# A change to a kernel

A Trainium2 kernel in raw Bass. Each change is traced through the code before it is run; then its result is given, and at the end why.

## The inputs

From the reference program:

~~~python
D_MODEL = 1024
BATCH = 1
SEQ = 512
DEPTH = 1
D_MIX = 1024
GDN_HEADS = 4
GDN_HEAD_DIM = 128
GDN_WIDTH = 512
GDN_CONV = 4
GDN_CHUNK = 64
DSA_HEADS = 4
DSA_HEAD_DIM = 64
DSA_WIDTH = 256
DSA_Q_RANK = 256
DSA_KV_RANK = 128
IDX_HEADS = 4
IDX_DIM = 64
DSA_TOPK_MAX = 256
Q_BLOCK = 128
CONV_CH = 256
CONV_WIDTH = 31
MEM_LEN = 256
XA_HEADS = 4
XA_HEAD_DIM = 128
XA_WIDTH = 512
D_FF = 4 * D_MODEL
EPS = 1e-6
IN_SPLITS = (3 * GDN_WIDTH, GDN_WIDTH, GDN_HEADS, GDN_HEADS,
             DSA_Q_RANK, DSA_KV_RANK, IDX_DIM, IDX_HEADS, 2 * CONV_CH)
N_IN = 3 * GDN_WIDTH + GDN_WIDTH + 2 * GDN_HEADS + DSA_Q_RANK + DSA_KV_RANK + IDX_DIM + IDX_HEADS + 2 * CONV_CH
CHUNK = 64
CONV_WIDTH_2 = D_MODEL
CONV_GROUPS = 16
CONV_K = 3
LRU_WIDTH = D_MODEL
LRU_HEADS = 16
LRU_HEAD_DIM = LRU_WIDTH // LRU_HEADS
LRU_CONV_K = 4
LRU_C = 8.0
D_FF_2 = ((-(-8 * D_MODEL // 3)) + 255) // 256 * 256
RMS_EPS = 1e-6
IN_TOTAL = sum(IN_WIDTHS)
_drawn_inputs = setup_inputs
def setup_inputs(seed=0):
    out = dict(first_inputs(seed))
    for name, value in second_inputs(seed + 1).items():
        if name != "x":
            out[name + "_2"] = value
    return out
def setup_inputs(seed=0):
    import zlib
    import numpy as np
    out = dict(_drawn_inputs(seed))
    spreads = {}
    factors = {'norm_mix': 2.742,
     'gdn_norm': 5.854,
     'dsa_q_norm': 8.0,
     'dsa_k_norm': 8.0,
     'conv_dw_b': 3.782,
     'conv_ln_g': 7.198,
     'conv_ln_b': 6.812,
     'norm_mem': 8.0,
     'norm_cross': 8.0,
     'xa_q_norm': 8.0,
     'xa_k_norm': 8.0,
     'norm_mlp': 2.82,
     'ln1_g_2': 3.825,
     'conv_b_b_2': 12.574,
     'lru_ba_2': 64.0,
     'lru_bx_2': 49.001,
     'gate_bias_2': 8.0,
     'ln2_g_2': 21.993}
    for name, (base, spread) in spreads.items():
        noise = np.random.default_rng([zlib.crc32(name.encode()), seed]).standard_normal(out[name].shape)
        drawn = base * np.exp(spread * noise) if base else spread * noise
        out[name] = __import__('jax').numpy.asarray(drawn.astype(out[name].dtype))
    for name, factor in factors.items():
        out[name] = (out[name] * factor).astype(out[name].dtype)
    return out
~~~

## The kernel

This version passes the check below. Parts that the changes do not touch are left out, as marked.

~~~python
from contextlib import ExitStack
import concourse.bass as bass
from concourse import mybir
P = 128
T = 512
D = 1024
KT = D // P
MEM = 256
TT = T // P
HEADS = 4
EPS = 1e-6
BLK = 8
PANEL = BLK * P
# ... lines 14 to 19 stand in the diff
TOPK = 128
MASKED = -3.0e38
TAKEN = -3.3e38
MT1, MTH = 24, 16
# ... lines 24 to 70 left out
FRONT_AT, TURN_AT, LEFT = {}, {}, {}
# ... lines 72 to 79 left out
TURNS = {1: ("vt1", 1, 8), 4: ("vt2", 2, 8), 7: ("vt3", 3, 8),
# ... lines 81 to 89 left out
class Count:
# ... lines 91 to 95 left out
    def leave(self, times):
        assert self.n == self.per, (self.n, self.per)
        self.base += times * self.per
        self.i, self.n = None, 0
    def at(self, k=0):
        v = self.base + self.n + k
        return v if self.i is None else self.i * self.per + v
    def step(self, k=1):
        self.n += k
        return self.at()
class Chain:
    def __init__(self, engine, sem):
        self.e, self.sem, self.c = engine, sem, Count()
    def __call__(self, ins):
        ins.then_inc(self.sem, 1)
        self.e.wait_ge(self.sem, self.c.step())
# ... lines 112 to 114 left out
def plan_memory(nc, ctx):
    k = Plan()
    top = [0]
    def sb(name, cols, dt=F32, at=None):
        cols = -(-cols // 8) * 8
        if at is None:
            at = top[0]
            top[0] += cols * 4
        return nc.alloc_sbuf_tensor_at(name, [P, cols], dt, offset=at), at + cols * 4
    base = (nc.sbuf_base + 63) // 64 * 64
    top[0] = base
    k.raw, _ = sb("raw", RAW * PANEL)
    k.w_lo, _ = sb("w_lo", SPLIT * PANEL, F32R)
    k.w_hi, _ = sb("w_hi", SPLIT * PANEL, F32R)
    k.x, a = sb("x", KT * T)
    k.g_at, b = sb("g_at", HEADS * T, at=a - KT * T * 4)
    k.g_b, _ = sb("g_b", 4 * T, at=b)
    k.g_o, _ = sb("g_o", HEADS * T, at=b)
    k.d_qi, b = sb("d_qi", 2 * T, at=b)
    k.const, _ = sb("const", NCONST)
    k.vec, _ = sb("vec", NVEC)
    k.eps, _ = sb("eps", 4)
    k.rstd, a = sb("rstd", T)
    k.d_rk, _ = sb("d_rk", T, at=a - T * 4)
    k.d_at, _ = sb("d_at", 4 * P, at=a - T * 4)
    k.sqacc, a = sb("sqacc", T)
    k.d_ki, _ = sb("d_ki", T, at=a - T * 4)
    k.sq, sq_end = sb("sq", 2 * T)
    k.g_sq, _ = sb("g_sq", 2 * T, at=sq_end - 2 * T * 4)
    k.g_p, _ = sb("g_p", 2 * T, at=sq_end - 2 * T * 4)
    k.tok, _ = sb("tok", NTOK)
    top[0] += (192 - top[0]) % 512
    h0 = top[0]
    k.h_hi, _ = sb("h_hi", KT * T, F32R)
    k.h_lo, _ = sb("h_lo", KT * T, F32R)
    r0 = top[0]
    l0 = h0 + KT * T * 4
    k.limit = nc.sbuf_usable_end
    k.x_rows, _ = sb("x_rows", KT * T, at=l0)
    k.y_hi, _ = sb("y_hi", KT * T, F32R, at=h0)
    k.y_lo, _ = sb("y_lo", KT * T, F32R, at=l0)
    k.g_vn, b = sb("g_vn", 4 * P, at=h0)
    k.g_s, b = sb("g_s", 4 * P, at=b)
    k.qkv, a = sb("qkv", 12 * T, at=r0)
    k.g_qk, a = sb("g_qk", HEADS * T, at=a)
    k.d_relu, _ = sb("d_relu", HEADS * T, at=a)
# ... lines 161 to 168 left out
    k.d_pt, _ = sb("d_pt", 2 * T, at=a)
    k.c_y, a = sb("c_y", 2 * (PAD + T), at=a)
    k.c_acc, a = sb("c_acc", 2 * T, at=a)
    k.c_t, _ = sb("c_t", 2 * T, at=a)
# ... lines 173 to 176 left out
    k.small_w, a = sb("small_w", 2 * 512 + P + 64, at=a)
    assert a <= k.limit, (a, k.limit)
    k.d_v, _ = sb("d_v", 2 * T, at=p0 + REST * T * 4)
# ... lines 180 to 185 stand in the diff
    k.m_rows, b = sb("m_rows", 2 * D, at=b)
    k.n_hi, b = sb("n_hi", KT * T, F32R, at=r0)
    k.n_lo, b = sb("n_lo", KT * T, F32R, at=b)
# ... lines 189 to 195 left out
    k.u_hi, b = sb("u_hi", MTH * T, F32R, at=r0)
    k.u_lo, b = sb("u_lo", MTH * T, F32R, at=b)
    k.u_t, b = sb("u_t", 4 * T, at=b)
    assert b <= k.limit
    k.ya_hi, b = sb("ya_hi", KT * T, F32R, at=r0)
# ... lines 201 to 203 left out
    k.mg_hi, _ = sb("mg_hi", KT * T, F32R, at=b)
    k.mg_lo, _ = sb("mg_lo", KT * T, F32R, at=b + KT * T * 4)
    k.gates, b = sb("gates", 2 * KT * T, at=b)
    k.ub_hi, _ = sb("ub_hi", T, F32R, at=sq_end - 2 * T * 4)
    k.ub_lo, _ = sb("ub_lo", T, F32R, at=sq_end - T * 4)
    k.s_t, b = sb("s_t", 9 * T, at=b)
    assert b <= k.limit, (b, k.limit)
    k.f_hi, b = sb("f_hi", FFN * T, F32R, at=r0)
    k.f_lo, b = sb("f_lo", FFN * T, F32R, at=b)
    k.f_t, b = sb("f_t", 4 * T, at=b)
# ... lines 214 to 216 left out
def signals(nc, ctx, k):
    def sem(name):
        return ctx.enter_context(nc.semaphore(name))
# ... lines 220 to 224 left out
    k.s_ld_m_rows = sem("ld_m_rows")
    k.s_ld_vec = sem("ld_vec")
    k.s_ld_small = sem("ld_small")
    k.s_split_done = sem("split_done")
    k.s_weights_hi = sem("weights_hi")
# ... lines 230 to 321 left out
    k.s_apt_mm = sem("apt_mm")
    k.s_apt_copied = sem("apt_copied")
    k.s_av_mm = sem("av_mm")
# ... lines 325 to 334 stand in the diff
    k.s_s2_gl = sem("s2_gl")
    k.s_s2_gsq = sem("s2_gsq")
    k.s_s2_gt = sem("s2_gt")
# ... lines 338 to 349 left out
    k.s_s2_ya = sem("s2_ya")
    k.s_s2_ya_hi = sem("s2_ya_hi")
    k.s_s2_free = sem("s2_free")
# ... lines 353 to 366 stand in the diff
          ("panels_b", 17, [PANEL] * 4),
          ("down", 8, [(b - a) * P for a, b in zip(DOWN_CUTS, DOWN_CUTS[1:])])]
class Panels(Count):
    def landed(self):
        v = 16 * ((self.base + self.n) // RAW) + 16
        return v if self.i is None else self.i * (16 * (self.per // RAW)) + v
    def unsplit(self, w=PANEL):
        at = (self.base + self.n) % RAW * PANEL
        return slice(at, at + w)
    def slot(self, w=PANEL):
        at = (self.base + self.n) % SPLIT * PANEL
        return slice(at, at + w)
def col(k, name, j=0, rows=slice(0, P)):
    at = VEC[name][0] + j
# ... lines 381 to 385 left out
def til(buf, j, n=1, w=T):
    return buf[:, j * w:(j + n) * w]
def rtil(buf, j, w=T):
    return buf[:, bass.ds(j * w, w)]
def sync_program(nc, k, d):
    e = nc.sync
    e.dma_start(k.vec[:, 0:NVEC], d.vec).then_inc(k.s_ld_vec, 16)
    for n in range(2):
        h = KT // 2
# ... lines 395 to 411 stand in the diff
                at += w
                pan.step()
            pan.leave(times)
def stream_array(d, name):
    return {"panels_a": d.panels_a, "mix": d.mix, "panels_b": d.panels_b, "down": d.down}[name]
def gpsimd_program(nc, k):
    e = nc.gpsimd
    TTn = e.tensor_tensor
    one = k.eps[:, 2:3]
    e.sem_inc(k.s_split_done, RAW)
    e.wait_ge(k.s_zeroed, 1)
    for m in range(KT):
        e.wait_ge(k.s_fed_hi, KT + m + 1)
        TTn(til(k.h_lo, m), til(k.x, m), til(k.h_hi, m).bitcast(F32), ALU.subtract).then_inc(k.s_fed_lo, 1)
    e.wait_ge(k.s_split_done, RAW + LEAD)
    pan = Panels(LEAD)
    def split():
        raw, hi, lo = k.raw[:, pan.unsplit()], k.w_hi[:, pan.slot()], k.w_lo[:, pan.slot()]
        e.wait_ge(k.landed[pan.n % RAW], pan.landed())
        e.wait_ge(k.s_panel_used, pan.at(1))
        TTn(hi, raw, one.broadcast_to([P, PANEL]), ALU.mult).then_inc(k.s_weights_hi, 1)
        e.wait_ge(k.s_weights_hi, pan.at(1))
        TTn(lo, raw, hi.bitcast(F32), ALU.subtract).then_inc(k.s_split_done, 1)
        pan.step()
# ... lines 436 to 453 left out
    first = FRONT_AT["q0"] + SPLIT + 1
    early = 8 + len(FRONT_AT)
    for p in range(LEAD, early):
        split()
        if p >= first:
            conv_add(p - first)
    for u in range(UNITS):
        masked(u)
        if early - first + u < CONV_TAPS:
            conv_add(early - first + u)
# ... lines 464 to 468 left out
class Acc:
# ... lines 470 to 474 left out
    def leave(self, times):
        for c in self.c:
            c.leave(times)
    def take(self, e, b):
        e.wait_ge(self.k.acc_free[b], self.c[b].step())
        return self.k.ps[b]
def tensor_program(nc, k):
    e = nc.tensor
    pan, acc = Panels(), Acc(k)
    e.sem_inc(k.s_panel_used, SPLIT)
# ... lines 485 to 488 left out
    def products(out, w_at, wn, a_hi, a_lo, first, last):
        for n, (w, a) in enumerate(((k.w_hi, a_hi), (k.w_hi, a_lo), (k.w_lo, a_hi))):
            mm = e.matmul(out, w[:, w_at:w_at + wn], a, start=first and n == 0, stop=last and n == 2)
        return mm
    def panel(out, hi, lo, tiles, first=True, last=True, at=0, done=True, w=T, ready=None):
        slot = pan.slot().start
        if at == 0:
            e.wait_ge(k.s_split_done, RAW + pan.at(1))
        for n, t in enumerate(tiles):
            if ready:
                e.wait_ge(ready[0], ready[1] + t + 1)
            mm = products(out, slot + (at + n) * P, P, hi[:, t * w:(t + 1) * w], lo[:, t * w:(t + 1) * w],
                          first and n == 0, last and n == len(tiles) - 1)
        if done:
            mm.then_inc(k.s_panel_used, 1)
            pan.step()
# ... lines 505 to 510 left out
    def front(name, a=0, b=KT, ready=None):
        bank = LEFT[name][0]
        out = acc.take(e, bank) if a == 0 else k.ps[bank]
        panel(out[:], k.h_hi, k.h_lo, range(a, b), first=a == 0, last=b == KT, at=a, done=b == KT, ready=ready)
# ... lines 515 to 518 left out
    e.sem_inc(k.s_ssq, 2)
    for m in range(HEADS):
# ... lines 521 to 527 left out
        panel(out[:, 0:MEM], k.m_hi, k.m_lo, range(KT), w=MEM, ready=(k.s_fed_lo, 0))
    for b in (2, 3):
        acc.take(e, b)
    for j in range(4):
        e.wait_ge(k.s_split_done, RAW + pan.at(1))
        slot = pan.slot().start
        for kk in range(2):
            t = 2 * j + kk
            for mt in range(2):
                a = t * MEM + mt * P
                for n, (m_, w) in enumerate(((k.m_hi, k.w_hi), (k.m_hi, k.w_lo), (k.m_lo, k.w_hi))):
                    mm = e.matmul(k.ps[2 + mt][:], m_[:, a:a + P], w[:, slot + kk * T:slot + (kk + 1) * T],
                                  start=t == 0 and n == 0, stop=t == KT - 1 and n == 2)
        mm.then_inc(k.s_panel_used, 1)
        pan.step()
# ... lines 543 to 565 left out
    front("rest", ready=(k.s_fed_lo, KT))
# ... lines 567 to 652 left out
    for m in range(3):
        e.wait_ge(k.s_d_sq, (2, 3, 1)[m])
        src = til(k.d_relu, m) if m < 2 else k.d_rk[:]
        two = blk.rearrange("p (a b) -> p a b", b=64)[:, :, 0]
        for c in range(TT):
            mm = e.matmul(k.ps[5][:, (m * TT + c) * 2:(m * TT + c) * 2 + 2], src[:, c * P:(c + 1) * P], two,
# ... lines 659 to 675 left out
    def turned(name, h, src, silu):
        e.wait_ge(k.s_g_silu, silu)
        out = acc.take(e, LEFT[name][0])
        for c in range(TT):
            mm = e.transpose(out[:, c * P:(c + 1) * P], til(k.qkv, src + h)[:, c * P:(c + 1) * P], ident)
# ... lines 681 to 714 left out
    for u in range(UNITS):
# ... lines 716 to 719 left out
        if u in TURNS:
            name, th, src = TURNS[u]
            turned(name, th, src, src + th + 1 if src == 8 else 1)
# ... lines 723 to 873 left out
    for j in range(0, KT, 2):
        width = 2 if j == 0 else 1
        for j0 in range(j, j + 2, width):
            outs = [acc.take(e, 4 + (j0 + n) % 2) for n in range(width)]
            slots = []
            for n in range(width):
                e.wait_ge(k.s_split_done, RAW + pan.at(1))
                slots.append(pan.slot().start)
                pan.step()
            for t in range(KT):
# ... lines 884 to 889 left out
                for out, slot in zip(outs, slots):
                    mm = products(out[:], slot + t * P, P, til(k.y_hi, t), til(k.y_lo, t), t == 0, t == KT - 1)
# ... lines 892 to 895 left out
    def queries(j, a, b):
        out = acc.take(e, j % 2) if a == 0 else k.ps[j % 2]
        panel(out[:], k.n_hi, k.n_lo, range(a, b), first=a == 0, last=b == KT, at=a, done=b == KT,
              ready=(k.s_fed_lo, 2 * KT))
# ... lines 900 to 905 left out
    def logits(h):
        e.wait_ge(k.s_aq_raw, h + 1)
        for half in range(2):
            if h:
                e.wait_ge(k.s_al_exp, 2 * (h - 1) + half + 1)
            for n in range(2):
                qt = 2 * half + n
                mm = e.matmul(k.ps[2 + half][:, n * MEM:(n + 1) * MEM], til(k.a_q, h)[:, qt * P:(qt + 1) * P],
# ... lines 914 to 933 left out
    def wo_part(tiles, heads):
        for n in tiles:
            if heads[0] == 0:
                acc.take(e, n)
                if n % 2 == 0:
                    e.wait_ge(k.s_split_done, RAW + pan.at(1))
                    wo_slots.append(pan.slot().start)
                    pan.step()
# ... lines 942 to 988 left out
    for j in range(4):
        panel(acc.take(e, j % 2)[:], k.h_hi, k.h_lo, range(KT), ready=(k.s_fed_lo, 3 * KT))
        if j == 0:
            sum_squares(4 * KT, 3, k.sqacc)
    for half in range(2):
        with e.Fori(0, MTH // 4 - (half == 0)) as i:
# ... lines 995 to 998 left out
            pan.leave(MTH // 4 - (half == 0))
            acc.leave(MTH // 4 - (half == 0))
        with e.Fori(0, KT // 2) as i:
            pan.enter(i, 4)
# ... lines 1003 to 1009 stand in the diff
            acc.leave(KT // 2)
    blocks = [(b, k.h_hi, k.h_lo, t, t == 0, t == KT - 1) for b in (0, 1, 4, 5) for t in range(KT)]
    blocks += [(b, k.ub_hi, k.ub_lo, 0, True, True) for b in (2, 3)]
    blocks += [(b, k.h_hi, k.h_lo, t, t == 0, t == KT - 1) for b in (6, 7, 2) for t in range(KT)]
    def mix_tile(u_lo, opening):
        for a, b in zip(MIX_CUTS, MIX_CUTS[1:]):
            e.wait_ge(k.s_split_done, RAW + pan.at(1))
            slot = pan.slot().start
# ... lines 1018 to 1020 left out
            for n in order:
                bank, hi, lo, t, first, last = blocks[n]
# ... lines 1023 to 1026 left out
                out = acc.take(e, bank) if first else k.ps[bank]
                mm = products(out[:], slot + (n - a) * P, P, til(hi, t), til(lo, t), first, last)
            mm.then_inc(k.s_panel_used, 1)
            pan.step()
# ... lines 1031 to 1041 left out
    for n, (hi, lo) in enumerate(both):
        out = acc.take(e, n)
        e.wait_ge(k.s_split_done, RAW + pan.at(1))
        slots.append(pan.slot().start)
# ... lines 1046 to 1048 left out
        pan.step()
# ... lines 1050 to 1063 left out
    with e.Fori(0, 2) as i:
        pan.enter(i, 4)
        acc.enter(i, [2, 2, 0, 0, 0, 0, 0, 0])
        for j in range(4):
            panel(acc.take(e, j % 2)[:], k.mg_hi, k.mg_lo, range(KT), ready=(k.s_mg_lo, 0))
        pan.leave(2)
        acc.leave(2)
    for j in range(4):
        panel(acc.take(e, j)[:], k.h_hi, k.h_lo, range(KT), ready=(k.s_fed_lo, 5 * KT))
# ... lines 1073 to 1081 left out
    with e.Fori(0, KT // 2) as i:
        pan.enter(i, 8)
        acc.enter(i, [1, 1, 0, 0, 0, 0, 0, 0])
        for j in range(2):
# ... lines 1086 to 1092 stand in the diff
    e.wait_ge(k.s_std, 6)
    for c in range(TT):
        e.matmul(k.ps[7][:, c:c + 1], k.sqacc[:, c * P:(c + 1) * P], ones[:, 0:1], start=c == 0, stop=False)
# ... lines 1096 to 1104 left out
def scalar_program(nc, k, d):
    e = nc.scalar
    A = e.activation
# ... lines 1108 to 1113 left out
    e.sem_inc(k.s_fed_sq, 2 * KT)
    fed = Count()
    def feed(src, gain, hi, w=T, split=True):
        e.wait_ge(k.s_sq_used, fed.at(1))
        if split:
            A(hi, src, ACT.Copy, scale=gain).then_inc(k.s_fed_hi, 1)
        A(k.sq[:, (fed.n % 2) * T:(fed.n % 2) * T + w], src, ACT.Square).then_inc(k.s_fed_sq, 1)
# ... lines 1121 to 1129 stand in the diff
        e.wait_ge(k.s_panel_used, ahead.at(1))
        A(k.w_hi[:, ahead.slot(w)], k.raw[:, ahead.unsplit(w)], ACT.Copy).then_inc(k.s_weights_hi, 1)
        ahead.step()
# ... lines 1133 to 1136 left out
    for m in range(KT):
        if m % (KT // 2) == 0:
            e.wait_ge(k.s_ld_mem[m // (KT // 2)], 16)
        A(til(k.m_hi, m, w=MEM), til(k.mem, m, w=MEM), ACT.Copy, scale=col(k, "norm_mem", m)).then_inc(k.s_fed_hi, 1)
        fed.step()
# ... lines 1142 to 1145 left out
    def x_squares(c):
        rows = k.x_rows[:, c * D:(c + 1) * D]
        return A(rows, rows, ACT.Square, accum_out=k.tok[:, TOK_RX + c:TOK_RX + c + 1])
    def keys(m):
        e.wait_ge(k.s_panel_used, SPLIT + m + 1)
        A(til(k.xk, m, w=MEM), k.ps[m % 2][:, 0:MEM], ACT.Copy).then_inc(k.acc_free[m % 2], 1)
    def normalised(m):
# ... lines 1153 to 1163 stand in the diff
    e.wait_ge(k.s_x_sums, 1)
# ... lines 1165 to 1191 stand in the diff
        ins = A(rows, rows, ACT.Square, accum_out=k.tok[:, TOK_RTOK + 2 + mt:TOK_RTOK + 3 + mt])
    ins.then_inc(k.s_x_sums, 1)
    e.wait_ge(k.s_x_sums, 2)
# ... lines 1195 to 1198 left out
    A(k.mem[:, 0:HEADS * MEM], k.xk[:], ACT.Square).then_inc(k.s_act_once, 1)
    e.dma_start(k.small_w[:], d.small_w).then_inc(k.s_ld_small, 16)
    e.dma_start(k.const[:, C_LEV:NCONST], d.const[:, C_LEV:NCONST]).then_inc(k.s_ld_masks, 16)
    def leave(name, dst, how=ACT.Copy):
# ... lines 1203 to 1205 left out
    def silu(name, tile, n, square=True):
        e.wait_ge(k.acc_free[LEFT[name][0]], LEFT[name][1])
        A(til(k.qkv, tile), til(k.qkv, tile), ACT.Silu).then_inc(k.s_g_silu, 1)
        if square:
# ... lines 1210 to 1212 left out
            A(til(k.g_sq, n % 2), til(k.qkv, tile), ACT.Square).then_inc(k.s_g_sq, 1)
    parts = Count()
    def conv_part():
# ... lines 1216 to 1221 left out
        A(til(k.c_m, n % 2), y, ACT.Copy, scale=col(k, "dw", CONV_TAPS - 1 - n)).then_inc(k.s_c_part, 1)
        parts.step()
    leave("rest", til(k.proj, REST))
    e.wait_ge(k.acc_free[LEFT["rest"][0]], LEFT["rest"][1])
    for half in range(2):
        e.dma_start(k.d_ki[64 * half:64 * half + 64, :],
                    k.proj[0:64, REST * T:(REST + 1) * T]).then_inc(k.s_ki_dup, 16)
    e.wait_ge(k.s_pe_once, PE_ONCE["d_gates"])
    A(k.tok[:, TOK_A:TOK_A + 48].rearrange("p (c w) -> p c w", c=TT),
      k.ps[4][:].rearrange("p (c w) -> p c w", c=TT)[:, :, 64:76], ACT.Copy).then_inc(k.s_act_once, 1)
# ... lines 1232 to 1276 left out
    A(k.d_rk[:], k.ps[4][:], ACT.Square).then_inc(k.s_d_sq, 1)
    A(k.d_k[:], k.ps[4][:], ACT.Copy).then_inc(k.s_act_once, 1)
    silu("v0", 8, 8, False)
    conv_part()
    for m in range(2):
        e.wait_ge(k.s_dq_mm, m + 1)
        A(til(k.d_relu, m), k.ps[m][:], ACT.Square).then_inc(k.s_d_sq, 1)
        A(til(k.d_q, m), k.ps[m][:], ACT.Copy, scale=col(k, "dsa_q"))
    for m in range(2):
        e.wait_ge(k.s_dq_mm, m + 3)
        A(til(k.d_qi, m), k.ps[2 + m][:], ACT.Copy).then_inc(k.s_qi_raw, 1)
# ... lines 1288 to 1308 left out
    leave("z0", til(k.proj, Z), ACT.Silu)
    conv_part()
    def turned_value(h):
# ... lines 1312 to 1315 left out
        for c in range(TT):
            t = TOK_SK + c * HEADS + h
            ins = A(k.qkv[:, (8 + h) * T + c * P:(8 + h) * T + (c + 1) * P], k.ps[bank][:, c * P:(c + 1) * P], ACT.Copy,
                    scale=k.tok[:, t:t + 1])
        ins.then_inc(k.acc_free[bank], 1)
    def turned_key(h):
# ... lines 1322 to 1326 left out
        for c in range(TT):
            t = TOK_EDEC + c * HEADS + h
            ins = A(k.g_ek[:, h * T + c * P:h * T + (c + 1) * P], k.ps[bank][:, c * P:(c + 1) * P], ACT.Copy,
                    scale=k.tok[:, t:t + 1])
        ins.then_inc(k.s_ek_done, 1)
        for c in range(TT):
            t = TOK_EKD + c * HEADS + h
            ins = A(k.g_kdec[:, h * T + c * P:h * T + (c + 1) * P], k.ps[bank][:, c * P:(c + 1) * P], ACT.Copy,
# ... lines 1335 to 1337 left out
    for h in range(HEADS):
        e.wait_ge(k.s_x_turned, h + 1)
        e.wait_ge(k.s_idx_used, 2 * HEADS + h + 1)
        A(til(k.g_x, h), k.ps[h][:], ACT.Copy).then_inc(k.s_x_first, 1)
    for u in range(UNITS):
# ... lines 1343 to 1345 left out
        A(k.g_p[:, (u % 2) * T:(u % 2) * T + T // 2], k.ps[u % 2][:, 0:T // 2], ACT.Copy).then_inc(k.s_p_copied, 1)
        if parts.at() < CONV_TAPS:
            conv_part()
        if FILL[u][2] == KT:
            leave(FILL[u][0], til(k.proj, Z + int(FILL[u][0][1])), ACT.Silu)
        if u in TURNS:
            name, h, src = TURNS[u]
            if src == 8:
# ... lines 1354 to 1356 left out
        if 0 <= u - 2 < UNITS - HEADS:
            lev = 1 + (u - 2) // HEADS
            e.wait_ge(k.s_xt_mm, u - 1)
            A(halves(til(k.g_xt, (u - 2) % HEADS), lev)[:, 1], halves(k.ps[4 + u % 2][:], lev)[:, 1],
              ACT.Copy).then_inc(k.s_xt_done, 1)
    for h in range(HEADS):
        e.wait_ge(k.s_wt_mm, h + 1)
        A(til(k.qkv, 4 + h), k.ps[WT_BANKS[h]][:], ACT.Copy, scale=-1.0).then_inc(k.s_wt_done, 1)
# ... lines 1365 to 1375 left out
        A(p, p, ACT.Exp, bias=k.tok[:, TOK_NM + u % 4:TOK_NM + u % 4 + 1],
          accum_out=k.tok[:, TOK_SUM + u % 8:TOK_SUM + u % 8 + 1]).then_inc(k.s_p_exp, 1)
    def turned(u):
        cw = (u // HEADS + 1) * P
        e.wait_ge(k.s_pt_mm, u + 1)
        A(k.d_pt[:, (u % 2) * T:(u % 2) * T + cw], k.ps[(6, 1)[u % 2]][:, 0:cw], ACT.Copy).then_inc(k.s_pt_copied, 1)
    def attended(c):
        e.wait_ge(k.s_o_turned, c + 1)
        A(k.y_hi[:, 4 * T:6 * T].rearrange("p (j t) -> p j t", j=2)[:, :, c * P:(c + 1) * P],
          k.ps[(7, 3)[c % 2]][:, 2 * P:4 * P].rearrange("p (j t) -> p j t", j=2), ACT.Copy).then_inc(k.s_att_hi, 1)
    def go_hi(h):
        e.wait_ge(k.s_go_norm, h + 1)
        A(til(k.y_hi, h), til(k.g_x, h), ACT.Copy).then_inc(k.s_go_hi, 1)
    for i in range(PAIRS):
# ... lines 1390 to 1394 left out
        if i % BEAT == 2 and i // BEAT < TT:
            c = i // BEAT
            e.wait_ge(k.s_o_part, c + 1)
            A(til(k.g_x, c), k.ps[2][:], ACT.Square).then_inc(k.s_go_sq, 1)
            A(til(k.g_o, c), k.ps[2][:], ACT.Copy).then_inc(k.s_o_copied, 1)
# ... lines 1400 to 1408 left out
    for j in range(2):
        e.wait_ge(k.s_c_norm, j + 1)
        A(til(k.c_t, j), til(k.c_acc, j), ACT.Silu, bias=col(k, "cln_b", j)).then_inc(k.s_c_silu, 1)
    go_hi(3)
    for j in range(2):
        e.wait_ge(k.s_c_silu, j + 1)
        A(til(k.y_hi, 6 + j), til(k.c_t, j), ACT.Copy).then_inc(k.s_mix_hi, 1)
    reload(1)
    def residual_feeds(gain, panels_per_tile=1, per=4, hi=None):
        with e.Fori(0, KT // per) as i:
            fed.enter(i, per)
            ahead.enter(i, per * panels_per_tile)
            for j in range(per):
# ... lines 1422 to 1424 left out
                g = k.vec[:, bass.ds(i * per + (VEC[gain][0] + j), 1)]
                feed(rtil(k.x, i * per + j), g, rtil(hi or k.h_hi, i * per + j))
            fed.leave(KT // per)
            ahead.leave(KT // per)
    e.wait_ge(k.s_split_done, RAW + FRONT)
    residual_feeds("norm_cross", hi=k.n_hi)
    def query_squares(h):
        e.wait_ge(k.s_aq_raw, h + 1)
        A(til(k.a_sq, h), til(k.a_q, h), ACT.Square).then_inc(k.s_aq_sq, 1)
# ... lines 1434 to 1437 left out
    def exps(h):
# ... lines 1439 to 1441 left out
        for half in range(2):
            for n in range(2):
                c = 2 * half + n
# ... lines 1445 to 1447 left out
                ins = A(k.a_p[:, at:at + MEM], k.ps[2 + half][:, n * MEM:(n + 1) * MEM], ACT.Exp,
# ... lines 1449 to 1451 left out
    def turned(h):
        for mt in range(2):
# ... lines 1454 to 1456 left out
            A(til(k.a_pt, 2 * (h % 2) + mt), k.ps[4 + mt][:], ACT.Copy).then_inc(k.s_apt_copied, 1)
    def attended(h):
        e.wait_ge(k.s_av_mm, h + 1)
        A(til(k.ao_hi, h), k.ps[6][:], ACT.Copy).then_inc(k.s_ao_hi_done, 1)
# ... lines 1461 to 1490 left out
    for half in range(2):
        with e.Fori(0, MTH // 4) as i:
            ahead.enter(i, 4)
# ... lines 1494 to 1504 stand in the diff
                ahead.enter(i, 4)
                for _ in range(4):
                    round_next()
# ... lines 1508 to 1511 left out
    with e.Fori(0, KT) as i:
# ... lines 1513 to 1516 left out
        A(k.ub_hi[:], st(0), ACT.Copy).then_inc(k.s_s2_uhi, 1)
        round_next(MIX_W[5])
        e.wait_ge(k.s_s2_gl, i + 1)
        A(st(2), st(1), ACT.Square).then_inc(k.s_s2_gsq, 1)
        e.wait_ge(k.s_s2_gt, i + 1)
        A(st(2), st(2), ACT.Sigmoid, scale=GELU_SCALE).then_inc(k.s_s2_gsig, 1)
        for n in range(2):
            round_next(MIX_W[6 + n])
            e.wait_ge(k.s_s2_gate, i * 2 + n + 1)
            g = rtil(k.gates, i + n * KT)
            A(g, g, ACT.Sigmoid, bias=k.vec[:, bass.ds(i + (VEC["gate_b"][0] + n * KT), 1)]).then_inc(k.s_s2_gate_done, 1)
        e.wait_ge(k.s_panel_used, i * 8 + (SPLIT + PAN_S6 + MIX_GATES + 1))
        A(st(3), k.ps[2][:], ACT.Sigmoid, bias=k.vec[:, bass.ds(i + VEC["lru_ba"][0], 1)]).then_inc(k.s_s2_r, 1)
        A(st(4), k.ps[3][:], ACT.Sigmoid, bias=k.vec[:, bass.ds(i + VEC["lru_bx"][0], 1)]).then_inc(k.s_s2_i, 1)
        e.wait_ge(k.s_s2_r, i + 1)
        A(st(6), st(3), ACT.Tanh, scale=k.tok[:, bass.ds(i + TOK_P8, 1)]).then_inc(k.s_s2_th, 1)
        A(st(5), st(3), ACT.Exp, scale=k.tok[:, bass.ds(i + TOK_N8, 1)]).then_inc(k.s_s2_a, 1)
        e.wait_ge(k.s_s2_a, i + 1)
        A(st(7), st(5), ACT.Square).then_inc(k.s_s2_a2, 1)
        round_next()
        e.wait_ge(k.s_s2_m, i + 1)
        A(st(7), st(7), ACT.Sqrt, bias=k.eps[:, 1:2]).then_inc(k.s_s2_s, 1)
        round_next()
        e.wait_ge(k.s_s2_yb, i + 1)
        A(rtil(k.yb_hi, i), st(8), ACT.Copy).then_inc(k.s_s2_yb_hi, 1)
        round_next()
        e.wait_ge(k.s_s2_ya, i + 1)
        A(rtil(k.ya_hi, i), st(3), ACT.Copy).then_inc(k.s_s2_ya_hi, 1)
        ahead.leave(KT)
    with e.Fori(0, KT // 2) as i:
        ahead.enter(i, 4)
        for j in range(2):
# ... lines 1549 to 1551 left out
            A(rtil(k.mg_hi, i * 2 + j), st(2 * j), ACT.Copy).then_inc(k.s_mg_hi, 1)
        ahead.leave(KT // 2)
    residual_feeds("ln2")
    root(6, k.rstd)
    with e.Fori(0, FFN // 2) as i:
# ... lines 1557 to 1567 stand in the diff
            if ahead.at() < PANELS:
                round_next(DOWN_W[ahead.at() % 4])
        e.wait_ge(k.s_x_new, fed.at(1) - 2 * KT)
        feed(til(k.x, m), None, None, split=False)
# ... lines 1572 to 1581 left out
def vector_program(nc, k):
# ... lines 1583 to 1585 left out
    TS, TTn, STT = e.tensor_scalar, e.tensor_tensor, e.scalar_tensor_tensor
    for b in range(8):
        e.sem_inc(k.acc_free[b], 1)
    e.memset(k.eps[:, 0:1], EPS)
    e.memset(k.eps[:, 1:2], 1e-30)
    e.memset(k.eps[:, 2:3], 1.0)
    e.memset(k.eps[:, 3:4], 64 * EPS)
    e.sem_inc(k.s_sq_used, 2 + 2 * KT)
    chain(e.memset(k.sqacc[:], 0.0))
    e.sem_inc(k.s_zeroed, 1)
    def feed(src, gain, hi, lo, w=T, split=True, sqacc=None):
        acc = (sqacc or k.sqacc)[:, 0:w]
        if split:
            e.wait_ge(k.s_fed_hi, fed.at(1))
            STT(out=lo, in0=src, scalar=gain, in1=hi.bitcast(F32), op0=ALU.mult,
                op1=ALU.subtract).then_inc(k.s_fed_lo, 1)
        e.wait_ge(k.s_fed_sq, fed.at(1))
        TTn(acc, acc, k.sq[:, (fed.n % 2) * T:(fed.n % 2) * T + w], ALU.add).then_inc(k.s_sq_used, 1)
        fed.step()
        e.wait_ge(k.s_sq_used, 2 + fed.at())
    def invert(n_norm, dst, w=T):
        e.wait_ge(k.s_std, n_norm)
        e.reciprocal(dst[:, 0:w], dst[:, 0:w]).then_inc(k.s_rstd, 1)
        e.wait_ge(k.s_rstd, n_norm)
# ... lines 1610 to 1616 stand in the diff
        raw, lo = k.raw[:, ahead.unsplit(w)], k.w_lo[:, ahead.slot(w)]
        e.wait_ge(k.s_weights_hi, ahead.at(1))
        TTn(lo, raw, k.w_hi[:, ahead.slot(w)].bitcast(F32), ALU.subtract).then_inc(k.s_split_done, 1)
        ahead.step()
    freed = [1 + n for n in FRONT_TAKES]
    e.wait_ge(k.s_ld_vec, 16)
    def rest(src, gain, hi, lo):
        e.wait_ge(k.s_fed_hi, fed.at(1))
        STT(out=lo, in0=src, scalar=gain, in1=hi.bitcast(F32), op0=ALU.mult, op1=ALU.subtract).then_inc(k.s_fed_lo, 1)
        fed.step()
    for m in range(KT):
        if m % (KT // 2) == 0:
            e.wait_ge(k.s_ld_mem[m // (KT // 2)], 16)
        rest(til(k.mem, m, w=MEM), col(k, "norm_mem", m), til(k.m_hi, m, w=MEM), til(k.m_lo, m, w=MEM))
# ... lines 1631 to 1637 stand in the diff
    for n in range(2):
        e.wait_ge(k.s_ld_x[n], 16)
    for m in range(KT):
# ... lines 1641 to 1649 stand in the diff
    e.wait_ge(k.s_panel_used, SPLIT + 8)
    for mt in range(2):
        TS(til(k.xv, mt), k.ps[2 + mt][:], k.tok[:, TOK_RTOK + mt:TOK_RTOK + mt + 1], None,
           ALU.mult).then_inc(k.acc_free[2 + mt], 1)
        e.wait_ge(k.acc_free[2 + mt], 2)
    e.sem_inc(k.s_v_done, 1)
# ... lines 1656 to 1706 left out
    def gated(j):
# ... lines 1708 to 1713 left out
        e.sem_inc(k.acc_free[bank], 1)
# ... lines 1715 to 1718 left out
    TTn(tok(TOK_EKD, 16), tok(TOK_LAST, 16), tok(TOK_DEC, 16), ALU.subtract).then_inc(k.s_dve_once, 1)
    taps = Count()
    def conv_taps(n):
        out = til(k.c_acc, 1)
        for _ in range(n):
# ... lines 1724 to 1733 left out
            taps.step()
# ... lines 1735 to 1739 left out
    for h in range(HEADS):
        e.wait_ge(k.s_decrow, h + 1)
        for c in range(TT):
            t_ = TOK_DEC + c * HEADS + h
            ins = TS(k.g_at[:, h * T + c * P:h * T + (c + 1) * P], k.ps[h][:, c * P:(c + 1) * P], k.tok[:, t_:t_ + 1],
                     0.0, ALU.subtract, ALU.min)
# ... lines 1746 to 1789 left out
    def first_inverse(h):
        chain(TTn(chunks(k.g_xt, h), chunks(k.g_at, h), spread(C_LEV), ALU.mult))
        TTn(chunks(k.g_xt, h), spread(C_ID), chunks(k.g_xt, h), ALU.subtract).then_inc(k.s_x_init, 1)
# ... lines 1793 to 1823 left out
    def link(ins):
        ins.then_inc(k.s_dve_chain, 1)
        return chain.c.step()
    found, replaced = [0] * TT, [0] * TT
    for u in range(UNITS):
        h, last, rounds = u % HEADS, u >= UNITS - HEADS, u % 3 < 2
        e.wait_ge(k.s_xp_mm, u + 1)
        if last:
            own = til(k.g_xt, h)[0:64, :].rearrange("p (c t) -> p c t", c=TT)[:, :, 64:P]
            part = k.ps[4 + u % 2][0:64, 0:T // 2].rearrange("p (c t) -> p c t", c=TT)
        else:
            lev = 1 + u // HEADS
            own, part = halves(til(k.g_x, h), lev)[:, 0], packed(k.ps[2 + u % 2][:, 0:T // 2], lev)
        TTn(own, own, part, ALU.subtract).then_inc(k.s_x_done, 1)
# ... lines 1838 to 1866 left out
    def attended(c):
        e.wait_ge(k.s_att_hi, c + 1)
        cols_ = lambda y: y[:, 4 * T:6 * T].rearrange("p (j t) -> p j t", j=2)[:, :, c * P:(c + 1) * P]
        TTn(cols_(k.y_lo), k.ps[(7, 3)[c % 2]][:, 2 * P:4 * P].rearrange("p (j t) -> p j t", j=2),
            cols_(k.y_hi).bitcast(F32), ALU.subtract).then_inc(k.s_att_lo, 1)
# ... lines 1872 to 1889 left out
    def lower(h):
        e.wait_ge(k.s_go_hi, h + 1)
        TTn(til(k.y_lo, h), til(k.g_x, h), til(k.y_hi, h).bitcast(F32), ALU.subtract).then_inc(k.s_go_lo, 1)
    for i in range(PAIRS):
# ... lines 1894 to 1932 left out
        if i == BEAT * TT + 1:
            e.wait_ge(k.s_act_once, ACT_ONCE["go_std"])
            chain(e.reciprocal(tok(TOK_RC, 20), tok(TOK_RC, 20)))
            e.sem_inc(k.s_dve_once, 1)
# ... lines 1937 to 1957 left out
    for j in range(2):
        e.wait_ge(k.s_mix_hi, j + 1)
        TTn(til(k.y_lo, 6 + j), til(k.c_t, j), til(k.y_hi, 6 + j).bitcast(F32), ALU.subtract).then_inc(k.s_mix_lo, 1)
    for n in range(2):
        e.wait_ge(k.s_ld_x[n], 32)
    def residual(pan0, panels_per_tile, gain, banks=2, feeds=True, per=4, hi=None, lo=None, bank0=0):
        chain(e.memset(k.sqacc[:], 0.0))
        with e.Fori(0, KT // per) as i:
            fed.enter(i, per if feeds else 0)
            ahead.enter(i, per * panels_per_tile)
            for j in range(per):
# ... lines 1969 to 1972 left out
                x = rtil(k.x, m)
# ... lines 1974 to 1976 left out
                if feeds:
                    e.sem_inc(k.s_x_new, 1)
                rest_next()
                if feeds:
                    g = k.vec[:, bass.ds(i * per + (VEC[gain][0] + j), 1)]
                    feed(x, g, rtil(hi or k.h_hi, m), rtil(lo or k.h_lo, m))
# ... lines 1983 to 1986 left out
    def residual_trailing(pan0, gain, banks=4):
        chain(e.memset(k.sqacc[:], 0.0))
        for m in range(KT + 1):
            if m < KT:
# ... lines 1991 to 1997 left out
                e.sem_inc(k.s_x_new, 1)
# ... lines 1999 to 2006 left out
    def queries(j):
# ... lines 2008 to 2011 left out
        e.sem_inc(k.s_aq_raw, 1)
# ... lines 2013 to 2019 left out
    def maxima(h):
        for half in range(2):
            t_ = TT * (h % 2) + 2 * half
            e.wait_ge(k.s_al_mm, 2 * h + half + 1)
            ins = e.tensor_reduce(tok(TOK_MX + t_, 2), k.ps[2 + half][:].rearrange("p (n m) -> p n m", n=2), AX.X, ALU.max)
# ... lines 2025 to 2029 left out
    def weights(h):
        for half in range(2):
            t_ = TT * (h % 2) + 2 * half
            e.wait_ge(k.s_al_exp, 2 * h + half + 1)
            chain(e.reciprocal(tok(TOK_R + t_, 2), tok(TOK_SUM + t_, 2)))
            for n in range(2):
                at = (h % 2) * TT * MEM + (2 * half + n) * MEM
                ins = TS(k.a_p[:, at:at + MEM], k.a_p[:, at:at + MEM], tok(TOK_R + t_ + n, 1), None, ALU.mult)
            ins.then_inc(k.s_al_norm, 1)
    def attended(h):
        e.wait_ge(k.s_ao_hi_done, h + 1)
        TTn(til(k.ao_lo, h), k.ps[6][:], til(k.ao_hi, h).bitcast(F32), ALU.subtract).then_inc(k.s_ao_lo_done, 1)
# ... lines 2042 to 2074 left out
    for half in range(2):
        pan0 = 48 + 32 * half
        with e.Fori(0, MTH // 4) as i:
            ahead.enter(i, 4)
            for j in range(4):
                m = i * 4 + j
                e.wait_ge(k.s_panel_used, m + (SPLIT + pan0 + 1))
# ... lines 2082 to 2092 stand in the diff
        residual(pan0 + 16, 2, "ln1", feeds=half == 1)
    invert(5, k.rstd)
    st = lambda n: til(k.s_t, n)
    with e.Fori(0, KT) as i:
# ... lines 2097 to 2105 left out
        for s in range(4):
            w = k.vec[:, bass.ds(i * 4 + (VEC["conv_b"][0] + 3 - s), 1)]
            if s == 0:
                ins = TS(u, st(7), w, k.vec[:, bass.ds(i + VEC["conv_bb"][0], 1)], ALU.mult, ALU.add)
# ... lines 2110 to 2116 left out
        TTn(k.ub_lo[:], u, k.ub_hi[:].bitcast(F32), ALU.subtract).then_inc(k.s_s2_ulo, 1)
        rest_next(MIX_W[4])
        leave(st(1), 1, 1)
        e.sem_inc(k.s_s2_gl, 1)
# ... lines 2121 to 2124 left out
        for n in range(2):
            leave(rtil(k.gates, i + n * KT), 4 + n, 2 + n)
            e.sem_inc(k.s_s2_gate, 1)
# ... lines 2128 to 2131 left out
        e.sem_inc(k.acc_free[2], 1)
        e.sem_inc(k.acc_free[3], 1)
# ... lines 2134 to 2146 left out
        TTn(rtil(k.yb_lo, i), st(8), rtil(k.yb_hi, i).bitcast(F32), ALU.subtract)
# ... lines 2148 to 2151 left out
        for s in range(3):
            w = k.vec[:, bass.ds(i * 3 + (VEC["conv_a"][0] + 2 - s), 1)]
# ... lines 2154 to 2160 left out
        TTn(rtil(k.ya_lo, i), st(3), rtil(k.ya_hi, i).bitcast(F32), ALU.subtract).then_inc(k.s_s2_free, 1)
# ... lines 2162 to 2167 left out
    with e.Fori(0, KT // 2) as i:
        chain.c.enter(i, 4)
        ahead.enter(i, 4)
        for j in range(2):
            for n in range(2):
                b = 2 * j + n
                e.wait_ge(k.s_panel_used, i * 4 + (SPLIT + PAN_S7 + b + 1))
                TTn(st(b), k.ps[b][:], rtil(k.gates, i * 2 + (j + n * KT)), ALU.mult).then_inc(k.acc_free[b], 1)
# ... lines 2176 to 2178 left out
            e.sem_inc(k.s_mg, 1)
            e.wait_ge(k.s_mg_hi, i * 2 + j + 1)
            ins = TTn(rtil(k.mg_lo, i * 2 + j), st(2 * j), rtil(k.mg_hi, i * 2 + j).bitcast(F32), ALU.subtract)
            chain(ins)
            e.sem_inc(k.s_mg_lo, 1)
# ... lines 2184 to 2189 left out
    with e.Fori(0, FFN // 2) as i:
        ahead.enter(i, 4)
        for j in range(2):
            for n in range(2):
                b = 2 * j + n
                e.wait_ge(k.s_panel_used, i * 4 + (SPLIT + PAN_S9 + b + 1))
# ... lines 2196 to 2208 stand in the diff
    chain(e.memset(k.sqacc[:], 0.0))
    for m in range(KT):
        for n in range(4):
# ... lines 2212 to 2216 left out
        e.sem_inc(k.s_x_new, 1)
# ... lines 2218 to 2261 left out
def kernel(**inputs):
# ... lines 2263 to 2278 left out
    panels_a = cat([wk, wv, panels(w_in), panels(a["w_out"][0]), panels(a["xa_wq"][0]), wo,
                    up[:MTH], dn[0], up[MTH:], dn[1]], 0)
# ... lines 2281 to 2309 left out
    arrays = {
        "xT": a["x"][0].T, "memT": a["mem"][0].T, "xN": a["x"][0], "memN": a["mem"][0], "const": constants(), "vec": vec, "small_w": small,
        "panels_a": panels_a, "mix": mix, "panels_b": panels_b, "down": down,
# ... lines 2313 to 2317 left out
    d.x_rows, d.m_rows = ap["xN"], ap["memN"]
    d.x, d.mem, d.const, d.vec, d.small_w = ap["xT"], ap["memT"], ap["const"], ap["vec"], ap["small_w"]
    d.panels_a, d.mix, d.panels_b, d.down = ap["panels_a"], ap["mix"], ap["panels_b"], ap["down"]
# ... lines 2321 to 2324 left out
~~~

## The check

Each version is built for the chip and then run in the instruction-level simulator with its race detector on. The run must end, and the outputs must be finite and agree with the reference within bounds. A version can fail by a data race, a semaphore race, a deadlock, NaN or inf, wrong values, a read of memory that it has not written, or a refusal by the build. The simulator fills memory that was never written with NaN and refuses most reads of bytes that still belong to an earlier tile.

## Change 1, to the kernel above

~~~diff
--- before.py
+++ after.py
@@ -14,6 +14,7 @@
 RAW = 2
 SPLIT = 4
 LEAD = 10
+FLIGHT = 4
 FRONT = 35
 PANELS = 276
 LEVELS = 7
@@ -180,6 +181,7 @@
     k.d_score_a, _ = sb("d_score_a", 5 * P, at=p0 + CQ * T * 4)
     k.g_ek, _ = sb("g_ek", HEADS * T, at=p0 + UG * T * 4)
     k.d_p, _ = sb("d_p", 4 * T, at=p0 + UG * T * 4)
+    k.raw_lead, _ = sb("raw_lead", LEAD * PANEL, at=r0 + 32 * 1024)
     k.mem, b = sb("mem", KT * MEM, at=r0)
     k.m_hi, b = sb("m_hi", KT * MEM, F32R, at=b)
     k.m_lo, b = sb("m_lo", KT * MEM, F32R, at=b)
@@ -325,10 +327,10 @@
     k.s_ao_hi_done = sem("ao_hi_done")
     k.s_ao_lo_done = sem("ao_lo_done")
     k.s_wo_first = sem("wo_first")
-    k.s_up_relu = sem("up_relu")
-    k.s_up_sq = sem("up_sq")
-    k.s_up_hi = sem("up_hi")
-    k.s_up_lo = sem("up_lo")
+    k.s_hid_first = sem("hid_first")
+    k.s_hid_act = sem("hid_act")
+    k.s_hid_hi = sem("hid_hi")
+    k.s_hid_lo = sem("hid_lo")
     k.s_s2_u = sem("s2_u")
     k.s_s2_uhi = sem("s2_uhi")
     k.s_s2_ulo = sem("s2_ulo")
@@ -353,14 +355,11 @@
     k.s_mg = sem("mg")
     k.s_mg_hi = sem("mg_hi")
     k.s_mg_lo = sem("mg_lo")
-    k.s_f_g = sem("f_g")
-    k.s_f_silu = sem("f_silu")
     k.s_f_hid = sem("f_hid")
-    k.s_f_hi_done = sem("f_hi_done")
-    k.s_f_lo_done = sem("f_lo_done")
     k.s_out_ready = sem("out_ready")
     k.s_out_sent = sem("out_sent")
     k.landed = [sem(f"landed{j}") for j in range(RAW)]
+    k.lead_landed = [sem(f"lead_landed{n}") for n in range(FLIGHT)]
     k.acc_free = [sem(f"acc_free{b}") for b in range(8)]
 STREAM = [("panels_a", 28, [PANEL] * 4),
           ("mix", 8, [(b - a) * P for a, b in zip(MIX_CUTS, MIX_CUTS[1:])]),
@@ -395,17 +394,27 @@
         e.dma_start(k.mem[:, n * h * MEM:(n + 1) * h * MEM].rearrange("p (k t) -> p k t", k=h),
                     d.mem[n * h * P:(n + 1) * h * P].rearrange("(k p) t -> p k t", p=P)).then_inc(k.s_ld_mem[n], 16)
     e.dma_start(k.const[:, 0:C_LEV], d.const[:, 0:C_LEV]).then_inc(k.s_ld_const, 16)
-    pan = Panels()
-    first = True
+    for n in range(LEAD):
+        if n >= FLIGHT:
+            e.wait_ge(k.lead_landed[n % FLIGHT], 16 * (n // FLIGHT))
+        e.dma_start(til(k.raw_lead, n, w=PANEL), d.panels_a[n]).then_inc(k.lead_landed[n % FLIGHT], 16)
+    pan = Panels(LEAD)
+    for j in range(RAW):
+        e.sem_inc(k.landed[j], 16 * (LEAD // RAW))
+    for _ in range(RAW):
+        e.dma_start(k.raw[:, pan.unsplit()], d.panels_a[pan.at()]).then_inc(k.landed[pan.n % RAW], 16)
+        pan.step()
     for name, times, widths in STREAM:
         src = stream_array(d, name)
+        skip = LEAD + RAW if name == "panels_a" else 0
+        times -= skip // len(widths)
         with e.Fori(0, times) as i:
             pan.enter(i, len(widths))
             at = 0
             for j, w in enumerate(widths):
                 e.wait_ge(k.s_split_done, pan.at(1))
                 if name in ("panels_a", "panels_b"):
-                    part = src[bass.ds(i * 4 + j, 1)].rearrange("a p n -> (a p) n")
+                    part = src[bass.ds(i * 4 + (skip + j), 1)].rearrange("a p n -> (a p) n")
                 else:
                     part = src[bass.ds(i, 1)].rearrange("a p n -> (a p) n")[:, at:at + w]
                 e.dma_start(k.raw[:, pan.unsplit(w)], part).then_inc(k.landed[j % RAW], 16)
@@ -1003,7 +1012,7 @@
             acc.enter(i, [1, 1, 0, 0, 0, 0, 0, 0])
             for j in range(2):
                 out = acc.take(e, j)[:]
-                ready = (k.s_up_lo, MTH * half)
+                ready = (k.s_hid_lo, MTH * half)
                 panel(out, k.u_hi, k.u_lo, range(0, 8), last=False, ready=ready)
                 panel(out, k.u_hi, k.u_lo, range(8, 16), first=False, ready=ready)
             pan.leave(KT // 2)
@@ -1086,7 +1095,7 @@
             out = acc.take(e, j)[:]
             for a, b in zip(DOWN_CUTS, DOWN_CUTS[1:]):
                 panel(out, k.f_hi, k.f_lo, range(a, b), first=a == 0, last=b == FFN,
-                      ready=(k.s_f_lo_done, 0))
+                      ready=(k.s_hid_lo, 2 * MTH))
         pan.leave(KT // 2)
         acc.leave(KT // 2)
     e.wait_ge(k.s_sq_used, 2 + 7 * KT - 1)
@@ -1121,9 +1130,9 @@
         fed.step()
     lead, ahead = Panels(), Panels(FRONT)
     def round_lead():
-        e.wait_ge(k.landed[lead.n % RAW], lead.landed())
+        e.wait_ge(k.lead_landed[lead.at() % FLIGHT], 16 * (lead.at() // FLIGHT) + 16)
         e.wait_ge(k.s_panel_used, lead.at(1))
-        A(k.w_hi[:, lead.slot()], k.raw[:, lead.unsplit()], ACT.Copy).then_inc(k.s_weights_hi, 1)
+        A(k.w_hi[:, lead.slot()], til(k.raw_lead, lead.at(), w=PANEL), ACT.Copy).then_inc(k.s_weights_hi, 1)
         lead.step()
     def round_next(w=PANEL):
         e.wait_ge(k.landed[(ahead.base + ahead.n) % RAW], ahead.landed())
@@ -1153,11 +1162,16 @@
         e.wait_ge(k.s_xn, m + 1)
         A(til(k.h_hi, m), til(k.x, m), ACT.Copy).then_inc(k.s_fed_hi, 1)
         fed.step()
+    def load_mem_rows():
+        e.dma_start(k.m_rows[:].rearrange("p (c d) -> p c d", c=2),
+                    d.m_rows.rearrange("(c p) d -> p c d", p=P)).then_inc(k.s_ld_m_rows, 16)
     round_lead()
     round_lead()
     e.wait_ge(k.s_ld_x_rows[0], 16)
     x_squares(0)
     x_squares(1)
+    round_lead()
+    keys(0)
     e.wait_ge(k.s_ld_x_rows[1], 16)
     x_squares(2)
     x_squares(3).then_inc(k.s_x_sums, 1)
@@ -1165,27 +1179,24 @@
     A(k.tok[:, TOK_RX:TOK_RX + TT], k.tok[:, TOK_RX:TOK_RX + TT], ACT.Sqrt, bias=k.eps[:, 0:1],
       scale=1.0 / D).then_inc(k.s_std, 1)
     round_lead()
-    keys(0)
+    keys(1)
     round_lead()
-    keys(1)
-    normalised(0)
     keys(2)
     round_lead()
+    keys(3)
+    normalised(0)
+    round_lead()
     normalised(1)
+    normalised(2)
     round_lead()
-    keys(3)
-    normalised(2)
     normalised(3)
+    normalised(4)
+    load_mem_rows()
     round_lead()
-    normalised(4)
     normalised(5)
-    e.dma_start(k.m_rows[:].rearrange("p (c d) -> p c d", c=2),
-                d.m_rows.rearrange("(c p) d -> p c d", p=P)).then_inc(k.s_ld_m_rows, 16)
+    normalised(6)
     round_lead()
-    normalised(6)
     normalised(7)
-    round_lead()
-    round_lead()
     e.wait_ge(k.s_ld_m_rows, 16)
     for mt in range(2):
         rows = k.m_rows[:, mt * D:(mt + 1) * D]
@@ -1494,11 +1505,11 @@
             for j in range(4):
                 m = i * 4 + j
                 round_next()
-                e.wait_ge(k.s_up_relu, m + (half * MTH + 1))
+                e.wait_ge(k.s_hid_first, m + (half * MTH + 1))
                 A(k.u_t[:, (2 + j % 2) * T:(3 + j % 2) * T], k.u_t[:, (j % 2) * T:(j % 2 + 1) * T],
-                  ACT.Square).then_inc(k.s_up_sq, 1)
-                e.wait_ge(k.s_up_sq, m + (half * MTH + 1))
-                A(rtil(k.u_hi, m), k.u_t[:, (2 + j % 2) * T:(3 + j % 2) * T], ACT.Copy).then_inc(k.s_up_hi, 1)
+                  ACT.Square).then_inc(k.s_hid_act, 1)
+                e.wait_ge(k.s_hid_act, m + (half * MTH + 1))
+                A(rtil(k.u_hi, m), k.u_t[:, (2 + j % 2) * T:(3 + j % 2) * T], ACT.Copy).then_inc(k.s_hid_hi, 1)
             ahead.leave(MTH // 4)
         if half == 0:
             with e.Fori(0, KT // 2) as i:
@@ -1557,11 +1568,11 @@
         ahead.enter(i, 4)
         for j in range(2):
             round_next()
-            e.wait_ge(k.s_f_g, i * 2 + j + 1)
-            A(til(k.f_t, j), til(k.f_t, j), ACT.Silu).then_inc(k.s_f_silu, 1)
+            e.wait_ge(k.s_hid_first, i * 2 + j + (2 * MTH + 1))
+            A(til(k.f_t, j), til(k.f_t, j), ACT.Silu).then_inc(k.s_hid_act, 1)
             round_next()
             e.wait_ge(k.s_f_hid, i * 2 + j + 1)
-            A(rtil(k.f_hi, i * 2 + j), til(k.f_t, j), ACT.Copy).then_inc(k.s_f_hi_done, 1)
+            A(rtil(k.f_hi, i * 2 + j), til(k.f_t, j), ACT.Copy).then_inc(k.s_hid_hi, 1)
         ahead.leave(FFN // 2)
     for m in range(KT):
         for _ in range(4):
@@ -1610,7 +1621,7 @@
     lead, ahead = Panels(), Panels(FRONT)
     def rest_lead():
         e.wait_ge(k.s_weights_hi, lead.at(1))
-        TTn(k.w_lo[:, lead.slot()], k.raw[:, lead.unsplit()], k.w_hi[:, lead.slot()].bitcast(F32),
+        TTn(k.w_lo[:, lead.slot()], til(k.raw_lead, lead.at(), w=PANEL), k.w_hi[:, lead.slot()].bitcast(F32),
             ALU.subtract).then_inc(k.s_split_done, 1)
         lead.step()
     def rest_next(w=PANEL):
@@ -1631,7 +1642,9 @@
     tok = lambda at, n: k.tok[:, at:at + n]
     rest_lead()
     rest_lead()
+    rest_lead()
     invert(1, tok(TOK_RX, TT), TT)
+    rest_lead()
     rest_lead()
     rest_lead()
     e.wait_ge(k.s_pe_once, PE_ONCE["x_row"])
@@ -1641,9 +1654,8 @@
         x = til(k.x, m)
         STT(out=x, in0=x, scalar=col(k, "norm_mix", m), in1=k.ps[4][:], op0=ALU.mult, op1=ALU.mult).then_inc(k.s_xn, 1)
         fed.step()
-        if m in (0, 2, 4, 6, 7):
+        if m in (0, 2, 4, 6):
             rest_lead()
-    rest_lead()
     e.wait_ge(k.s_std, 2)
     TS(tok(TOK_RTOK + 4, 2), tok(TOK_RTOK + 2, 2), EPS / D, EPS * EPS, ALU.mult, ALU.add)
     invert(2, tok(TOK_RTOK, 2), 2)
@@ -2082,11 +2094,11 @@
                 STT(out=til(k.u_t, j % 2), in0=k.ps[j % 2][:], scalar=0.0, in1=k.rstd[:], op0=ALU.max,
                     op1=ALU.mult).then_inc(k.acc_free[j % 2], 1)
                 e.wait_ge(k.acc_free[j % 2], i * 2 + (freed[j % 2] + j // 2 + 1))
-                e.sem_inc(k.s_up_relu, 1)
+                e.sem_inc(k.s_hid_first, 1)
                 rest_next()
-                e.wait_ge(k.s_up_hi, m + (half * MTH + 1))
+                e.wait_ge(k.s_hid_hi, m + (half * MTH + 1))
                 TTn(rtil(k.u_lo, m), til(k.u_t, 2 + j % 2), rtil(k.u_hi, m).bitcast(F32),
-                    ALU.subtract).then_inc(k.s_up_lo, 1)
+                    ALU.subtract).then_inc(k.s_hid_lo, 1)
             ahead.leave(MTH // 4)
         for b in range(2):
             freed[b] += MTH // 2
@@ -2196,13 +2208,13 @@
                 TTn(til(k.f_t, j + 2 * n), k.ps[b][:], k.rstd[:], ALU.mult).then_inc(k.acc_free[b], 1)
                 e.wait_ge(k.acc_free[b], i + (freed[b] + 1))
                 if n == 0:
-                    e.sem_inc(k.s_f_g, 1)
+                    e.sem_inc(k.s_hid_first, 1)
                 rest_next()
-            e.wait_ge(k.s_f_silu, i * 2 + j + 1)
+            e.wait_ge(k.s_hid_act, i * 2 + j + (2 * MTH + 1))
             TTn(til(k.f_t, j), til(k.f_t, j), til(k.f_t, 2 + j), ALU.mult).then_inc(k.s_f_hid, 1)
-            e.wait_ge(k.s_f_hi_done, i * 2 + j + 1)
+            e.wait_ge(k.s_hid_hi, i * 2 + j + (2 * MTH + 1))
             TTn(rtil(k.f_lo, i * 2 + j), til(k.f_t, j), rtil(k.f_hi, i * 2 + j).bitcast(F32),
-                ALU.subtract).then_inc(k.s_f_lo_done, 1)
+                ALU.subtract).then_inc(k.s_hid_lo, 1)
         ahead.leave(FFN // 2)
     for b in range(4):
         freed[b] += FFN // 2
~~~

### Trace

1. The hunks, in order.
 - `FLIGHT = 4`, and `k.raw_lead`: LEAD*PANEL fp32 at `r0 + 32 * 1024`.
 - Semaphores: `s_up_*` and `s_f_g/f_silu/f_hi_done/f_lo_done` become four `s_hid_*`; `lead_landed[0..3]` is added.
 - Sync: panels 0-9 go to `raw_lead`, `landed[j]` is pre-raised by 80, panels 10 and 11 go to `raw`, and the loop skips 12.
 - Tensor: two `ready` pairs are renamed, the second with base 2*MTH.
 - Scalar: `round_lead` reads `raw_lead`; keys, normalised, leads and the m_rows load are reordered; MLP waits are renamed.
 - Vector: `rest_lead` reads `raw_lead`, is called at other points, and MLP waits are renamed.

2. Space. PANEL is 1024, so `raw_lead` is 10*4096 = 40960 bytes, from r0+32768 to r0+73728. The first MLP's `u_hi`, `u_lo` and `u_t` take 32+32+8 KiB from r0 and end at the same byte, under `assert b <= k.limit`. It fits.

3. Neighbours alive at the same time. `mem` is r0..8K, `m_hi` 8..16K, `m_lo` 16..24K and `m_rows` 24..32K, ending where `raw_lead` starts. `x_rows` lies at l0, which is `h_lo`, below r0. No printed buffer live in the lead phase overlaps. `xk` is written by `keys` in that phase and its address is left out. It must outlive the mixing buffers to serve the cross attention, but that does not give its address.

4. Later owners of r0+32K..72K. `d_relu` takes 32..40K, and `proj` follows at an unprinted p0. Could the scalar queue's `leave("rest", til(k.proj, REST))` overwrite slot 9 while vector still reads it? `front("rest", ready=(k.s_fed_lo, KT))` waits `s_fed_lo` up to 16. That needs gpsimd's last `h_lo`, hence `normalised(7)`, hence `s_xn` 8. Vector issues that STT at m=7, after the lead of panel 9 at m=6. The Trainium skill gives VectorE a strict FIFO, and says the next op does not start until the pipe empties, so the read is over. Gpsimd's panel work starts only after `e.wait_ge(k.s_split_done, RAW + LEAD)`, when every `rest_lead` has finished. `small_w` is loaded soon after the leads; it sits behind `c_y`, `c_acc` and others, its exact offset not printed.

5. Lead DMAs. n=0..3 issue freely on four semaphores. n=4 waits `lead_landed[0]` for 16, n=8 waits 32, n=9 waits `lead_landed[1]` for 32. One transfer per semaphore is in flight, which meets the Trainium skill's rule that partial counts of two transfers may mix. Scalar waits `16 * (lead.at() // FLIGHT) + 16`: panel 0 at 16, panel 5 at 32, panel 9 at 48. Totals reach 48, 48, 32, 32. Vector reads only after `s_weights_hi`, which follows that wait.

6. The pre-raised `landed`. 16*(10//2) = 80. Panel 10's consumer computes 16*5+16 = 96 on `landed[0]`, and panel 11 does so on `landed[1]`. The DMA brings 80 to 96, so the value cannot be met early. The Trainium skill does warn that a DMA semaphore should be dedicated and 0 at first DMA use. Here sync raises it first, on the queue that later issues the DMA. Counts are exact and remain multiples of 16; whether a builder objects is not shown.

7. The shortened stream. `Panels(LEAD)` gives at()=10, 11, raw halves 0 and 1. Does `pan.enter` cope with n=2 already stepped? `leave` asserts `self.n == self.per`, and the passing `fed` steps straight-line before `fed.enter`, so `enter` must fold n into base, giving 12. times = 28-3 = 25. The first trip waits `s_split_done` 13: two pre-counted plus panels 0..10, so slot 0 is drained. Source index is i*4+12+j: 12 first, 60 at i=12, 111 last, of 112. `leave(25)` gives base 112, as before. `mix` and `panels_b` have skip 0.

8. Lead counts. Scalar: two, one before `keys(0)`, one after Sqrt, one after `keys(1)`, one after `keys(2)`, one after `normalised(0)`, one after 2, one after 4, one after 6: ten. Vector: three, then `invert(1)`, three, then m=0,2,4,6: ten.

9. Can the new interleave deadlock? `round_lead` of index n needs panel n-4 used.
 - Panels 0..2 are split before `invert(1)`, and `keys(0)` needs only panel 0.
 - Index 3 follows Sqrt on scalar and the invert on vector. `keys(1)` and `keys(2)` use panels already split; index 4 needs panel 0, index 5 panel 1; `keys(3)` needs panel 3.
 - Vector then waits `x_row` with six leads done, where the old order had four.
 - `normalised(0)` needs STT 0; index 6 follows it and vector takes it at m=0. Index 7 comes after normalised 1 and 2, taken at m=2. Index 8 needs panel 4 used and index 9 panel 5; both are split before the x_row wait.
 No cycle appears on these lines.

10. The x_row matmul itself is in lines left out. If it stood ahead of panel 0 on the tensor queue, `keys(0)` before Sqrt would close a cycle; at m=1 or later, before panel 4, it does not. The printed lines do not place it, so this stays a risk and not a finding.

11. PSUM. `keys` empties banks 0 and 1 in order and raises `acc_free`; panel m+2 takes the bank only then. Values use banks 2 and 3, the row bank 4. Order within each bank is unchanged.

12. m_rows load. It moves one normalised step earlier; its bytes have no earlier user and `s_ld_m_rows` is still awaited.

13. Hidden-layer semaphores. The first MLP raises each by 16 per half, 32 in total. `s_hid_lo` is awaited at 1..16, then 17..32. In the gated MLP `s_hid_first`, `s_hid_act` and `s_hid_hi` are awaited from i=0,j=0 at 33, a middle i=5,j=1 at 44, and last i=10,j=1 at 54. Increments number 32+22 = 54. The down panels wait 32+t+1, ending 54. Each semaphore keeps one incrementing engine, in FIFO order, so no other increment satisfies a wait. Four names go and four `lead_landed` arrive, so the total is unchanged.

14. Weighing. Every printed count, slot and index agrees, and no fault is found. The riskiest access is the 40 KiB `raw_lead` overlay beneath `d_relu` and `proj`; for the first `proj` write it is closed by `front("rest", ready=(k.s_fed_lo, KT))` and vector's order. Remaining doubts are the unseen `xk` and x_row places and the pre-raised DMA semaphore. The forecast is a pass.

Verdict before the run: it passes the check (chance of passing: 75 in 100).

### Result

The version failed with a semaphore race.

~~~text
SemaphoreRace: DVE (I-2438) increments semaphore 111:split_done from 4 to 5 and is not ordered after PE (I-4804)'s wait for it >= 3, which can be met by Pool (I-377) (incremented it to 2) and also by this update: on hardware the wait may pass after either.
~~~

## Trying a fix

The message says that DVE's increment of split_done from 4 to 5, the third `rest_lead`, has no order after PE's wait for at least 3 at panel 0. That wait should count Pool's `e.sem_inc(k.s_split_done, RAW)`, worth 2, and one DVE increment. Three DVE increments alone also make 3. Before the change, sync's `e.wait_ge(k.s_split_done, pan.at(1))` asked for 1 before panel 0 was loaded, so Pool's 2 preceded the landing, scalar's rounding and DVE's split. The new `for n in range(LEAD):` loads have no such wait. Lead index 2 also needs no used panel, since SPLIT is 4. A repair can order DVE's increments after Pool's. A wait for RAW on vector does so directly and leaves the lead loads free; the later lead increments follow it too.

~~~diff
--- before.py
+++ after.py
@@ -1631,4 +1631,5 @@
         ahead.step()
     freed = [1 + n for n in FRONT_TAKES]
+    e.wait_ge(k.s_split_done, RAW)
     e.wait_ge(k.s_ld_vec, 16)
     def rest(src, gain, hi, lo):
~~~

Only Pool can bring split_done to 2 before vector passes the new wait, so every DVE increment follows Pool's, and PE's wait for 3 is no longer met without it. Pool raises the 2 before its `s_zeroed` wait, so no printed cycle appears and no total changes. The wait adds no count to track. Remaining risks are faults the first one hid: the 40 KiB overlay at addresses partly unprinted, the unseen x_row place and the pre-raised `landed` semaphores. Chance of passing: 83 in 100.

The patched version passed the check.

The run confirms that the added wait removes the race and that no second fault shows; the patched version was not run on a chip. The wait is real order, so the patch cures the reported race. Vector's memory feeds and first splits now wait for Pool's opening increment. A wait for `RAW` on sync before the lead loads would also order them, but would hold back the loads.

## Why change 1 failed

The rule comes from settled reading of the tools: an increment that a wait did not count is safe when it is ordered after the wait, or after the increments which the wait counted. Before the change, the load's own wait for 1 gave DVE's splits the second kind of order, since only Pool could supply that first count.

The message says the hardware wait may pass after either. By the arithmetic that is harmless: a late Pool increment only makes waits demand more splits, and three splits include panel 0. So the message reports missing order, and no wrong value follows from it on these lines. The patch supplies that order and changes no count.

The trace in hindsight. No step asked whether the opening increment of `s_split_done` is ordered before DVE's splits. Step 7 counted it only as part of a total, "two pre-counted plus panels 0..10"; that total holds even if Pool is late. Step 13 asked for "one incrementing engine" only of the hidden-layer semaphores. Step 5 traced the new loads without listing the wait they lost. Printed code showed it: the new lead loop waits on `lead_landed` alone, Pool increments before any wait of its own, and nothing printed makes DVE's first splits wait for Pool. Step 14's "no fault is found" rests on counts, slots and indices, which do agree, and leaves this order out of its remaining doubts.

Step 4 also leaned too hard on "the next op does not start until the pipe empties". The Trainium skill's VectorE page says a next op that is not held starts earlier, and that the DRAIN does not make a same-engine read-after-write safe. The message does not concern that overlay. The doubt in step 6 over the pre-raised `landed` is no fault for this check: the patched version keeps it and passed. Step 10's open doubt about x_row likewise did not decide the result.

To carry over. When a change moves loads off a wait, check whether that wait also ordered one engine's pre-increment before another engine's increments of the same semaphore. Each increment that a wait did not count, and by which the wait can also be met in place of a counted one, needs an order after that wait, or after the increments which the wait counted. A threshold that stays right when the pre-increment arrives late does not by itself satisfy the checker.
